# Six-layer transformer: attention and feed-forward layers, then retention with stick-breaking attention

A Trainium2 kernel in Tile, and a series of changes to it. Each change is traced through the code, then its result is given.

The kernel carries 256 rows as two blocks of 128 through four `layer1` layers and two `layer2` layers. Weights stream in as pieces and are split, like the activations, into a high and a low F32R part, and `mm` adds three products per chunk into a PSUM bank. The scalar and vector engines empty the banks into tiles from pools with a fixed number of slots, such as `s2` with 26. Attention, retention and stick-breaking work is emitted between matmul steps by `tick`, and `until` emits it until a label is done. Semaphores and slots come from the framework, which follows the reads and writes of each tile.

## The inputs

The reference program's inputs, by name, type and shape:

~~~text
x: float32 [1, 256, 1024]
mem: float32 [1, 256, 1024]
positions: int32 [1, 256]
mem_ln_g: float32 [1024]
mem_ln_b: float32 [1024]
w_in_a: float32 [2, 1024, 3144]
idx_kn_g: float32 [2, 64]
idx_kn_b: float32 [2, 64]
w_in_b: float32 [1, 1024, 2560]
w_in_c: float32 [1, 1024, 2560]
w_mem_kv: float32 [4, 1024, 512]
w_out: float32 [4, 1024, 1024]
ln1_g: float32 [4, 1024]
ln1_b: float32 [4, 1024]
w_gate_up: float32 [4, 1024, 5632]
w_down: float32 [4, 2816, 1024]
ln2_g: float32 [4, 1024]
ln2_b: float32 [4, 1024]
c_2: float32 [1, 1024]
norm_g_2: float32 [2, 1024]
w_ada_2: float32 [2, 1024, 3072]
b_ada_2: float32 [2, 3072]
w_in_2: float32 [2, 1024, 4096]
w_out_2: float32 [2, 1024, 1024]
final_g_2: float32 [1024]
~~~

## The kernel

This version passes the check below. Parts that the changes do not touch are left out, as marked.

~~~python
import math
from contextlib import ExitStack
import ml_dtypes
import numpy as np
import concourse.bass as bass
import concourse.tile as tile
from concourse import mybir
F32 = mybir.dt.float32
F32R = mybir.dt.float32r
BF16 = mybir.dt.bfloat16
I32 = mybir.dt.int32
AF = mybir.ActivationFunctionType
ALU = mybir.AluOpType
AX = mybir.AxisListType
P = 128
S = 256
D = 1024
TB = 2
HD = 64
NH = 12
MIX = NH * HD
DFF = 2816
ALPHA = 8 ** 0.25
NEG = -1e30
TOPK = 64
ROPE_HALF = 8
ROPE_THETA = 500000.0
RH = 4
SBH = 8
RAW_BUFS = 5
W_BUFS = 8
S2_BUFS = 26
S1_BUFS = 12
XT_BUFS = 2
AHEAD = 3
MIXED = (1, 2)
PRI = 60
LN_OFF = 7
H_OFF = 4
NAT_OFF = 4
RATE = 100
BC_BUFS = 4
ROT_OFF = 6
MEM_OFF = 5
MEM_AT = 9
KN_OFF = 14
EARLY = 7
TURN_OFF = 3
def _two_pi_parts():
    def cut(v, bits):
        m, e = math.frexp(v)
        return math.ldexp(math.floor(m * 2 ** bits), e - bits)
# ... lines 53 to 100 left out
    def __init__(self, needs, s0, s1, s2):
        self.needs, self.s0, self.s1, self.s2 = needs, s0, s1, s2
        self.label = None
class _Net:
# ... lines 105 to 131 left out
    def pool(self, name, bufs, ctx=None, **kw):
        return (ctx or self.ctx).enter_context(self.tc.tile_pool(name=name, bufs=bufs, **kw))
    def s2(self, shape, dt=F32, name="s2t"):
        return self.s2p.tile([P] + list(shape), dt, name=name, tag="t")
    def s1(self, shape, dt=F32, name="s1t"):
        return self.s1p.tile([P] + list(shape), dt, name=name, tag="t")
    def small(self, n, name, dt=F32):
        if n > 16:
            return self.tiny.tile([P, n], dt, name=name, tag="n128", bufs=5)
        return self.tiny.tile([P, n], dt, name=name, tag="n8" if n <= 8 else "n16")
    def mm_bank(self, tb):
        return self.mmp[tb].tile([P, 512], F32, name="mm%d" % tb, tag="t")
    def at_bank(self):
        return self.atp.tile([P, 512], F32, name="at", tag="t")
    def evac(self, out, in_, scale=None):
        self.nc.scalar.activation(out, in_, AF.Copy, scale=1.0 if scale is None else scale)
    def tick(self):
        due = [f for n, f in self.later if n <= 1]
        self.later = [(n - 1, f) for n, f in self.later if n > 1]
        for f in due:
            f()
        self.credit = min(self.credit + RATE, 2 * 100)
        while self.credit >= 100:
            self.credit -= 100
            if not self.side_step():
                break
    def side_step(self):
# ... lines 159 to 164 left out
        return False
    def first(self):
        return self.tc.high_priority(offset=PRI)
    def put_off(self, n, f):
        self.later.append((n, f))
    def until(self, label):
        while label not in self.done:
            if self.side_step():
                continue
            if not self.later:
                raise RuntimeError("nothing leads to " + str(label))
            n = min(k for k, _ in self.later)
            due = [f for k, f in self.later if k == n]
            self.later = [(k - n, f) for k, f in self.later if k > n]
            for f in due:
                f()
# ... lines 181 to 209 left out
    def load_w(self, src, kc0, m, c0, n):
        nc = self.nc
        raw = self.rawp.tile([P, 1024], F32, name="raw", tag="t")
# ... lines 213 to 223 left out
        hi = self.wp.tile([P, 1024], F32R, name="wh", tag="h")
        lo = self.wp.tile([P, 1024], F32R, name="wl", tag="l")
# ... lines 226 to 230 left out
    @staticmethod
    def pieces(name, src, nk, c0, n, kcs=None, short=False):
        per = 1024 // n
        kcs = list(range(nk)) if kcs is None else kcs
# ... lines 235 to 243 left out
        return out
    def take(self, spec):
        k = self.taken
        while self.order[k][0] == "ada":
            k += 1
        assert self.order[k] is spec, (self.order[k], spec)
        self.taken = k + 1
        self.ensure(k + 1 + AHEAD)
        return self.tiles.pop(k)
    def mm(self, ps, xT, wt, first, last):
        nc = self.nc
        for i, ((xh, xl), (wh, wl)) in enumerate(zip(xT, wt)):
            nc.tensor.matmul(ps, xh, wh, start=first and i == 0, stop=False)
            nc.tensor.matmul(ps, xh, wl, start=False, stop=False)
            nc.tensor.matmul(ps, xl, wh, start=False, stop=last and i == len(wt) - 1)
    def units(self, group, xT, need=None, split=False):
        got = {}
        banks = {}
        def step(u, i, tb):
            pieces, n, post = group[u]
            if i == 0:
                banks[u, tb] = self.mm_bank(tb)
            ps = banks[u, tb][:, 0:n]
            spec = pieces[i]
            if (u, i) not in got:
                got[u, i] = self.take(spec)
            k0, m = spec[2], spec[3]
            self.mm(ps, xT[tb][k0:k0 + m], got[u, i], i == 0, i == len(pieces) - 1)
            if i == len(pieces) - 1:
                post(ps, tb)
        order = [(u, i) for u, (pieces, _, _) in enumerate(group) for i in range(len(pieces))]
        if split:
            for tb in range(TB):
                if need:
                    self.until(need + str(tb))
                for u, i in order:
                    step(u, i, tb)
                    self.tick()
            return
        for u, i in order:
            for tb in range(TB):
                if need and (u, i) == order[0]:
                    self.until(need + str(tb))
                step(u, i, tb)
                self.tick()
    def out_units(self, parts, label, turn, post):
        got = {}
        xT = {}
        steps = [(tb, n, hf, a, spec) for tb in range(TB) for n, part in enumerate(parts)
                 for hf, pcs in enumerate(part) for a, spec in enumerate(pcs)]
        banks = {}
        for k, (tb, n, hf, a, spec) in enumerate(steps):
            if (tb, n) not in xT:
                self.until(label(n, tb))
                xT[tb, n] = turn(n, tb)
            if (tb, hf) not in banks:
                banks[tb, hf] = self.mm_bank(tb)
            pcs = parts[n][hf]
            if tb == 0:
                got[n, hf, a] = self.take(spec)
            k0 = spec[2] - pcs[0][2]
            end = n == len(parts) - 1 and a == len(pcs) - 1
            self.mm(banks[tb, hf], xT[tb, n][k0:k0 + spec[3]], got[n, hf, a], n == 0 and a == 0, end)
            for s in steps[k + 1:k + 1 + TURN_OFF]:
                if s[:2] not in xT and label(s[1], s[0]) in self.done:
                    xT[s[:2]] = turn(s[1], s[0])
            if end:
                post(hf, banks[tb, hf], tb)
            self.tick()
    def transposes(self, nat, n):
        ps = self.at_bank()
        for j in range(n):
            self.nc.tensor.transpose(ps[:, j * P:(j + 1) * P], nat[:, j * P:(j + 1) * P], self.ident)
        return ps
    def to_T(self, nat, n=4):
        nc = self.nc
        ps = self.transposes(nat, n)
        slot = self.s2 if n > 2 else self.s1
        hi = slot([n * P], F32R, name="Th")
        lo = slot([n * P], F32R, name="Tl")
        nc.scalar.activation(hi, ps[:, 0:n * P], AF.Copy)
        nc.vector.tensor_tensor(lo, ps[:, 0:n * P], hi.bitcast(F32), op=ALU.subtract)
        return [(hi[:, j * P:(j + 1) * P], lo[:, j * P:(j + 1) * P]) for j in range(n)]
    def halves(self, t):
        n = t.shape[1]
        hi = self.s2([n, P], F32R, name="Th")
        lo = self.s2([n, P], F32R, name="Tl")
        self.nc.scalar.activation(hi, t, AF.Copy)
        self.nc.vector.tensor_tensor(lo, t, hi.bitcast(F32), op=ALU.subtract)
        return [(hi[:, j, :], lo[:, j, :]) for j in range(n)]
    def tr32(self, nat, n):
        ps = self.transposes(nat, n)
        out = (self.s2 if n > 2 else self.s1)([n, P], name="T32")
        self.evac(out, ps[:, 0:n * P].rearrange("p (n t) -> p n t", t=P))
        return out
    def pair_T(self, nats, tb, pair):
        nc = self.nc
        if not pair:
            pair += [self.xtp.tile([P, 2, 1024], F32R, name="xhl", tag="x") for _ in range(2)]
# ... lines 343 to 353 left out
    def both(pair, k):
        t = pair[k // 4][:, :, k % 4 * S:k % 4 * S + S]
        return t[:, 0, :], t[:, 1, :]
# ... lines 357 to 401 left out
    def mean_var(self, st):
        mv = self.small(2, "mv")
        self.nc.vector.bn_aggr(mv, st.rearrange("p (a b) -> p a b", b=6))
        return mv
    def norm_apply(self, t, mv, rs, g, b, out):
        nc = self.nc
        for i in range(2):
# ... lines 409 to 412 left out
    def row_bc(self, row, n=D):
        t = self.bcp.tile([P, n], F32, name="bc", tag="t")
        self.nc.sync.dma_start(t, row.to_broadcast([P, n]))
        return t
    def add_norm(self, tb, hf, half, g, b, hold=False):
        nc = self.nc
        x = self.x[tb]
        with self.first():
            if hf == 0:
                t = self.xp.tile([P, D], F32, name="x", tag="t")
# ... lines 423 to 434 left out
    def setup(self):
# ... lines 436 to 438 left out
        x = self.x = [self.xp.tile([P, D], F32, name="x", tag="t") for _ in range(TB)]
# ... lines 440 to 447 left out
        self.ident = self.const.tile([P, P], F32, name="ident")
# ... lines 449 to 468 left out
        self.negI = self.const.tile([P, P], BF16, name="negI")
        nc.vector.tensor_scalar(self.negI, self.ident, NEG, None, op0=ALU.mult)
        self.mhalf = self.const.tile([P, 8], F32, name="mhalf")
        nc.gpsimd.memset(self.mhalf, -0.5)
        self.blocked = self.const.tile([P, 5, S], BF16, name="blocked")
        nc.sync.dma_start(self.blocked, C["c_blocked"])
        self.causal = self.blocked[:, 0, S - P:S]
    def rope_setup(self):
# ... lines 477 to 502 left out
        self.rc = self.const.tile([P, TB, 2, 16], F32, name="rc")
        self.rs = self.const.tile([P, TB, 2, 16], F32, name="rs")
# ... lines 505 to 510 left out
    def mem_norm(self):
# ... lines 512 to 520 left out
        def norm(tb):
# ... lines 522 to 531 left out
            self.put_off(5, turn(tb))
        def turn(tb):
            def f():
                self.mT[tb] = self.to_T(m[tb, 0]) + self.to_T(m[tb, 1])
                self.done.add("memT%d" % tb)
            return f
        for tb in range(TB):
            self.put_off(MEM_OFF + 3 * tb, lambda tb=tb: norm(tb))
    def mem_tiles(self):
        self.mkT = [self.memp.tile([P, 2, S], F32R, name="mkT" + c) for c in "hl"]
        self.mv = self.memp.tile([P, TB, 256], F32, name="mvt")
    def put_memkv(self, i):
        nc = self.nc
        if i:
            mk_d = self.dram.tile([P, 2, S], F32, name="mk_d%d" % i)
            mv_d = self.dram.tile([P, TB, 256], F32, name="mv_d%d" % i)
            self.mk_d[i], self.mv_d[i] = mk_d, mv_d
        else:
            self.mem_tiles()
        def post(ps, tb):
            nat = self.s2([512], name="mkv")
            if i:
                self.evac(nat, ps)
                nc.sync.dma_start(mv_d[:, tb, :], nat[:, 256:512])
            else:
                self.evac(nat[:, 0:256], ps[:, 0:256])
                self.evac(self.mv[:, tb, :], ps[:, 256:512])
            def turn():
                t = self.transposes(nat, 2)[:, 0:256].rearrange("p (n t) -> p n t", t=P)
                if i:
                    kt = self.s1([2, P], name="kt")
                    self.evac(kt, t)
                    nc.sync.dma_start(mk_d[:, :, tb * P:(tb + 1) * P], kt)
                else:
                    hi, lo = [m[:, :, tb * P:(tb + 1) * P] for m in self.mkT]
                    with self.first():
                        nc.scalar.activation(hi, t, AF.Copy)
                        nc.vector.tensor_tensor(lo, t, hi.bitcast(F32), op=ALU.subtract)
                    if tb:
                        self.done.add("mem")
            self.put_off(2, turn)
        return post
    def mem_load(self, i):
        nc = self.nc
# ... lines 576 to 583 left out
    def rope(self, x, out, kinds, tb):
        nc = self.nc
        m = x.shape[1] // HD // len(kinds)
        w = m * 16
        t1 = self.small(len(kinds) * w, "t1")
        t2 = self.small(len(kinds) * w, "t2")
        if len(kinds) == 1:
            view = lambda t, d: t.rearrange("p (h d) -> p h d", d=d)
            bc = lambda t, lo, hi: t[:, tb, kinds[0], lo:hi].unsqueeze(1).to_broadcast([P, m, hi - lo])
            part = lambda t, lo, hi: t[:, :, lo:hi]
        else:
            view = lambda t, d: t.rearrange("p (c h d) -> p c h d", d=d, c=2)
            bc = lambda t, lo, hi: t[:, tb, :, lo:hi].unsqueeze(2).to_broadcast([P, 2, m, hi - lo])
            part = lambda t, lo, hi: t[:, :, :, lo:hi]
        xv, ov, a, b = view(x, HD), view(out, HD), view(t1, 16), view(t2, 16)
        nc.vector.tensor_tensor(a, part(xv, 0, 16), bc(self.rc, 0, 16), op=ALU.mult)
        nc.vector.tensor_tensor(part(b, 0, 8), part(xv, 8, 16), bc(self.rs, 0, 8), op=ALU.mult)
        nc.vector.tensor_tensor(part(b, 8, 16), part(xv, 0, 8), bc(self.rs, 8, 16), op=ALU.mult)
        nc.vector.tensor_tensor(part(ov, 0, 16), a, b, op=ALU.add)
    def evac_rest(self, out, x, scale=None):
        rest = lambda t: t.rearrange("p (h d) -> p h d", d=HD)[:, :, 16:HD]
        self.evac(rest(out), rest(x), scale=scale)
    def tr_pair(self, nat, n):
        ps = self.transposes(nat, n)[:, 0:n * P].rearrange("p (n t) -> p n t", t=P)
        hi, lo = [(self.s2 if n > 2 else self.s1)([n, P], F32R, name="q" + c) for c in "hl"]
        self.nc.scalar.activation(hi, ps, AF.Copy)
        self.nc.vector.tensor_tensor(lo, ps, hi.bitcast(F32), op=ALU.subtract)
        return hi, lo
    def nat_T(self, ps, n, tb, into, label, rope=True, scale=None, off=None, pair=False):
        nat = (self.s2 if n > 256 else self.s1)([n], name="nat")
        if rope:
            self.evac_rest(nat, ps, scale)
            self.rope(ps, nat, [1 if scale is None else 0], tb)
        else:
            self.evac(nat, ps, scale=scale)
        def turn():
            into[label] = self.tr_pair(nat, n // P) if pair else self.tr32(nat, n // P)
            self.done.add(label)
        self.put_off(off or NAT_OFF, turn)
    def qk_T(self, ps, tb, into, g):
        nat = self.s2([512], name="nat")
        self.evac_rest(nat[:, 0:256], ps[:, 0:256], scale=0.125)
        self.evac_rest(nat[:, 256:512], ps[:, 256:512])
        self.rope(ps, nat, [0, 1], tb)
        def turn():
            t = self.tr32(nat, 4)
            for n, c in enumerate("qk"):
                lab = "%s%s%d" % (c, g, tb)
                into[lab] = t[:, 2 * n:2 * n + 2]
                self.done.add(lab)
# ... lines 634 to 692 left out
    def scale_rows(self, p, z):
# ... lines 694 to 696 left out
        nc.vector.tensor_tensor(p, p, rz.unsqueeze(2).to_broadcast(list(p.shape)), op=ALU.mult)
    def put_oT(self, oT, rows, c0, ps):
        nc = self.nc
        n = ps.shape[1]
# ... lines 701 to 708 left out
    def softmax_blocks(self, needs, pairs, nblk, oT):
        nc = self.nc
        W = nblk * P
        per = 512 // W
        out = []
        for h0 in range(0, len(pairs), per):
            st = {}
            def s0(st=st, fs=pairs[h0:h0 + per]):
                cols = st["cols"] = [[f() for f in col] for col in zip(*fs)]
                n = len(fs)
                views = self.logits_pair([[h[:3] for h in col] for col in cols], W)
                nm = self.small(2 * n, "nm")
                for i, v in enumerate(views):
                    nc.vector.tensor_reduce(nm[:, i * n:(i + 1) * n], v, axis=AX.X, op=ALU.max, negate=True)
                if 2 * n * W <= 512:
                    t = self.s2([2 * n, W], name="p")
                    st["p"] = [t]
                    parts = [t[:, 0:n], t[:, n:2 * n]]
                else:
                    parts = st["p"] = [self.s2([n, W], name="p") for _ in range(2)]
                z = self.small(2 * n, "z")
                for i, (p, v) in enumerate(zip(parts, views)):
                    for j in range(n):
                        k = i * n + j
                        nc.scalar.activation(p[:, j, :], v[:, j, :], AF.Exp, bias=nm[:, k:k + 1], accum_out=z[:, k:k + 1])
                rz = self.small(2 * n, "rz")
                nc.vector.reciprocal(rz, z)
                for i, p in enumerate(st["p"]):
                    k = p.shape[1]
                    nc.vector.tensor_tensor(p, p, rz[:, i * k:(i + 1) * k].unsqueeze(2).to_broadcast([P, k, W]), op=ALU.mult)
# ... lines 739 to 742 left out
            def s2(st=st):
                cols, pT = st["cols"], st["pT"]
                n = len(cols[0])
                o = self.at_bank()[:, 0:n * P].rearrange("p (h t) -> p h t", t=P)
                for j in range(n):
                    for kb in range(nblk):
                        for i, col in enumerate(cols):
                            nc.tensor.matmul(o[i * HD:(i + 1) * HD, j, :], col[j][3][kb], pT[i][:, j, kb, :],
                                             start=kb == 0, stop=kb == nblk - 1)
                self.put_oT(oT, slice(0, P), cols[0][0][4], o)
            out.append(_Block(needs, s0, s1, s2))
        return out
    def dilated_blocks(self, needs, g, tb, q, k, V, oT):
        nc = self.nc
        nblk = tb + 1
        W = nblk * P
# ... lines 759 to 794 left out
        def s1():
            st["pT"] = self.turn_p(st["p"], 2, nblk)
        def s2():
            o = self.at_bank()[:, 0:3 * P].rearrange("p (c t) -> p c t", t=P)
            for par, c, lo, hi in ((0, 0, 0, P), (1, 2, 0, P)):
                for kb in range(nblk):
                    nc.tensor.matmul(o[lo:hi, c, :], V(kb)[:, c * P + lo:c * P + hi], st["pT"][:, par, kb, :],
                                     start=kb == 0, stop=kb == nblk - 1)
            for kb in range(nblk):
                for par, lo, hi in ((0, 0, HD), (1, HD, P)):
                    nc.tensor.matmul(o[lo:hi, 1, :], V(kb)[:, P + lo:P + hi], st["pT"][:, par, kb, :],
                                     start=kb == 0, stop=kb == nblk - 1)
            self.put_oT(oT, slice(0, P), 3 * g, o)
        return [_Block(needs, s0, s1, s2)]
    def select(self, tb, qi, ki, wi, into):
        nc = self.nc
        nblk = tb + 1
        W = nblk * P
# ... lines 813 to 854 left out
        self.done.add("sel%d" % tb)
    def memkv_after(self, i, n, plan):
        if i or n not in (2, 3):
            return []
        return plan["memkv"][:1] if n == 2 else plan["memkv"][1:]
    def plan1(self, i):
        I = self.I
# ... lines 862 to 864 left out
        A, B, C, E = 0, MIX, 2 * MIX, 3 * MIX
        if kind == 1:
            def pick(name, c0, g):
                view = w[:, c0:c0 + MIX].rearrange("r (g x) -> r g x", x=256)[:, :, g * P:(g + 1) * P]
                return self.pieces(name, view, 8, None, 384), 384, name
# ... lines 870 to 917 left out
    def layer1(self, i, plan):
# ... lines 919 to 921 left out
        T = {}
        V = {}
# ... lines 924 to 926 left out
        def head(kind_, tb, h):
# ... lines 928 to 930 left out
            return T["%s%d%d" % (kind_, h // 4, tb)][b:b + 64, h % 4 // 2, :]
        def post(name):
            def f(ps, tb):
                lab = name + str(tb)
                if name[:2] == "qk":
                    self.qk_T(ps, tb, T, name[2])
                elif name == "v2qm":
                    V["v2", tb] = self.v_tile(ps[:, 0:256], 256)
                    self.done.add("v2%d" % tb)
                    self.nat_T(ps[:, 256:512], 256, tb, T, "qm%d" % tb, rope=False, scale=0.125, pair=True)
                elif name == "v01":
                    v = self.v_tile(ps, 512)
                    for g in range(2):
                        V["v%d" % g, tb] = v[:, 256 * g:256 * g + 256]
                        self.done.add("v%d%d" % (g, tb))
                elif name[0] == "q" and name != "qi":
                    self.nat_T(ps, ps.shape[1], tb, T, lab, rope=name != "qm", scale=0.125, pair=name == "qm")
                elif name[0] == "k":
                    self.nat_T(ps, ps.shape[1], tb, T, lab)
                elif name == "qi":
                    self.nat_T(ps, 512, tb, T, lab)
                elif name == "tail":
                    w = self.small(8, "wi")
                    nc.vector.tensor_scalar(w, ps[:, 0:8], 512.0 ** -0.5, None, op0=ALU.mult)
                    wi[tb] = w
                    kn = self.small(128, "kn")
                    nc.vector.tensor_copy(kn[:, 0:64], ps[:, 8:72])
                    self.nat_T(ps[:, 72:328], 256, tb, T, "qm%d" % tb, rope=False, scale=0.125, pair=True)
                    st = self.small(6, "kst")
                    nc.vector.bn_stats(st, kn[:, 0:64])
                    mv = self.mean_var(st)
                    rs = self.rstd(mv[:, 1:2], 1e-5)
                    nc.vector.scalar_tensor_tensor(kn[:, 0:64], kn[:, 0:64], mv[:, 0:1], self.kn[:, 0:64], op0=ALU.subtract, op1=ALU.mult)
                    nc.vector.scalar_tensor_tensor(kn[:, 0:64], kn[:, 0:64], rs[:, 0:1], self.kn[:, 64:128], op0=ALU.mult, op1=ALU.add)
                    self.rope(kn[:, 0:64], kn[:, 0:64], [1], tb)
                    nc.vector.tensor_copy(kn[:, 64:128], kn[:, 0:64])
                    def turn():
                        T["ki%d" % tb] = self.tr32(kn, 1)
                        self.done.add("ki%d" % tb)
                    self.put_off(KN_OFF, turn)
                elif name[0] == "v":
                    V[name, tb] = self.v_tile(ps, ps.shape[1])
                    self.done.add(lab)
            return f
# ... lines 975 to 1007 left out
        if kind == 0:
            self.kn = self.memp.tile([P, 128], F32, name="kn_gb")
# ... lines 1010 to 1025 left out
        def out_post(hf, ps, tb):
            self.add_norm(tb, hf, ps, g1, b1, hold=tb == 1)
            if hf == 1:
                def turn():
                    x = self.x[tb]
                    with self.first():
                        x1T[tb] = self.pair_T([x[:, 0:512], x[:, 512:1024]], tb, x1pair)
                    self.done.add("ffT%d" % tb)
                self.put_off(LN_OFF, turn)
        self.out_units(plan["out"], lambda part, tb: "attn%d" % tb if kind == 1 else "attn%d%d" % (part, tb),
                       lambda part, tb: [[t[:, j, :] for t in oT[tb][part]] for j in range(4)], out_post)
        g2 = self.row_bc(I["ln2_g"][i:i + 1])
        b2 = self.row_bc(I["ln2_b"][i:i + 1])
        if i == self.n1 - 1 and self.n2:
            self.load_mod(0)
        hT = [[], []]
        def gu_post(ps, tb):
            h = self.s1([256], name="h")
            nc.scalar.activation(h, ps[:, 0:256], AF.Silu)
            nc.vector.tensor_tensor(h, h, ps[:, 256:512], op=ALU.mult)
            def turn():
                hT[tb] += self.to_T(h, 2)
                self.done.add("hT%d" % tb)
            self.put_off(H_OFF, turn)
        def gu_T():
            h = {}
            def both(t, v):
                self.evac(t, v[:, 1, :])
                nc.vector.tensor_tensor(t, t, v[:, 0, :], op=ALU.add)
            def gate(c, v):
                half, k = c // 2, c % 2
                if k == 0:
                    h[half] = self.s2([2, S], name="h")
                t = h[half]
                both(t[:, k, :], v)
                if k:
                    nc.scalar.activation(t, t, AF.Silu)
            def up(c, v):
                half, k = c // 2, c % 2
                if k == 0:
                    h["u"] = self.s2([2, S], name="u")
                t, u = h[half], h["u"]
                both(u[:, k, :], v)
                if k == 0:
                    return
                nc.vector.tensor_tensor(t, t, u, op=ALU.mult)
                hi = self.s2([2, S], F32R, name="hh")
                lo = self.s2([2, S], F32R, name="hl")
                nc.scalar.activation(hi, t, AF.Copy)
                nc.vector.tensor_tensor(lo, t, hi.bitcast(F32), op=ALU.subtract)
                for k in range(2):
                    for tb in range(TB):
                        c = slice(tb * P, (tb + 1) * P)
                        hT[tb].append((hi[:, k, c], lo[:, k, c]))
            return gate, up
        first = plan["gu"][0]
        self.units([(pcs, w, gu_post) for pcs, w, _ in first], x1T, need="ffT", split=True)
        for g in plan["gu"][1:]:
            self.units_wide([(pcs, bank, f) for (pcs, _, _), bank, f in
                             zip(g, (lambda c: self.mm_bank(c // 2), lambda c: self.at_bank()), gu_T())], x1pair)
        accs = [[self.mm_bank(tb), self.mm_bank(tb)] for tb in range(TB)]
        for a, part in enumerate(plan["down"]):
            got = {}
            for tb in range(TB):
# ... lines 1090 to 1099 left out
                if a == 2:
# ... lines 1101 to 1103 left out
                    elif i < self.n1 - 1:
                        def turn(tb=tb):
                            x = self.x[tb]
                            if tb == 0:
                                self.pair = []
                            with self.first():
                                self.xT[tb] = self.pair_T([x[:, 0:512], x[:, 512:1024]], tb, self.pair)
                            self.done.add("x%d_%d" % (i + 1, tb))
                        self.put_off(LN_OFF, turn)
                    self.tick()
    def ada_setup(self):
# ... lines 1115 to 1117 left out
        self.cact = self.const.tile([P, 8], F32, name="cact")
        nc.scalar.activation(self.cact, c, AF.Silu)
        self.rows = [self.dram.tile([1, 3 * D], F32, name="row%d" % i) for i in range(self.n2)]
        self.fold = self.const.tile([P, 32], F32, name="fold")
        nc.vector.tensor_reduce(self.fold, self.ident.rearrange("p (a j) -> p j a", j=32), axis=AX.X, op=ALU.add)
        self.adain, self.adag, self.adared = [], [], []
        for l in range(self.n2):
            b = self.const.tile([32, 96], F32, name="bcol%d" % l)
            nc.sync.dma_start(b, I["b_ada_2"][l:l + 1].rearrange("o (k p) -> p (o k)", p=32))
            g = self.const.tile([32, 32], F32, name="gcol%d" % l)
# ... lines 1128 to 1130 left out
            self.adared.append(self.const.tile([P, 96], F32, name="adared%d" % l))
    def load_ada(self, l, ch, kq):
# ... lines 1133 to 1137 left out
        raw = self.rawp.tile([P, 1024], F32, name="raw", tag="t")
# ... lines 1139 to 1175 left out
    def rms_part(self, x, c, k, w):
        nc = self.nc
        n = c.stop - c.start
        if k == 0:
            self.squares = self.small(4, "ss")
        sq = self.s2([512], name="sq")
        nc.scalar.activation(sq[:, 0:n], x[:, c], AF.Square, accum_out=self.squares[:, k:k + 1])
        if w is None:
            return None
        y = self.s2([512], name="xw")
        nc.vector.tensor_tensor(y[:, 0:n], x[:, c], w[:, c], op=ALU.mult)
        return y[:, 0:n]
    def rms_r(self, n):
        nc = self.nc
        v = self.small(1, "v")
        nc.vector.tensor_reduce(v, self.squares[:, 0:n], axis=AX.X, op=ALU.add)
        nc.vector.tensor_scalar(v, v, 1.0 / D, 1e-6, op0=ALU.mult, op1=ALU.add)
        r = self.small(1, "r")
        nc.gpsimd.tensor_tensor(r, v, self.mhalf[:, 0:1], op=ALU.pow)
        return r
# ... lines 1196 to 1213 left out
    def retention(self, tb, T, V):
# ... lines 1215 to 1222 left out
        for h0 in range(0, RH, per):
            ps = self.at_bank()
            v = ps.rearrange("p (h b t) -> p h b t", h=per, b=nblk)
            for h in range(h0, h0 + per):
                for kb in range(nblk):
                    nc.tensor.matmul(v[:, h - h0, kb, :], T["rk%d" % kb][:, h, :], qT[:, h, :], start=True, stop=True)
            s = self.s2([per, nblk, P], name="sT")
            for h in range(h0, h0 + per):
                sT[h] = s[:, h - h0]
                nc.vector.tensor_tensor(sT[h], v[:, h - h0], self.decay[h][:, 2 - nblk:2, :], op=ALU.mult)
            yield True
        o = self.at_bank()
        for h in range(RH):
            for kb in range(nblk):
# ... lines 1237 to 1243 left out
        r = self.rstd(mvs.rearrange("p (h a) -> p a h", a=2)[:, 1, :], 1e-6)
        y = T["rg%d" % tb]
        yv = y.rearrange("p (h d) -> p h d", d=P)
        nc.vector.tensor_tensor(yv, yv, r.unsqueeze(2).to_broadcast([P, RH, P]), op=ALU.mult)
        for h in range(RH):
            c = slice(h * P, (h + 1) * P)
            nc.vector.scalar_tensor_tensor(y[:, c], o[:, c], mvs[:, 2 * h:2 * h + 1], y[:, c], op0=ALU.subtract, op1=ALU.mult)
        self.done.add("ret%d" % tb)
        yield True
    def stick_blocks(self, tb, T, V):
        nc = self.nc
        nblk = tb + 1
        per = 4 // nblk
        out = []
        y = T["y%d" % tb] = self.s2([4, P], name="yT")
        for h0 in range(0, 4, per):
            st = {}
            def s0(st=st, h0=h0):
                banks = [self.at_bank() for _ in range(2)]
                views = [ps.rearrange("p (b h t) -> p b h t", b=nblk, h=per) for ps in banks]
                blk = self.blocked[:, 4, S - P:S].unsqueeze(1).to_broadcast([P, per, P])
                for v in views:
                    nc.tensor.matmul(v[:, nblk - 1], self.negI, blk, start=True, stop=False)
                for i in range(per):
                    for kb in range(nblk):
                        for par, v in enumerate(views):
                            b = 64 * par
                            nc.tensor.matmul(v[:, kb, i, :], T["sk"][h0 + i][b:b + 64, kb * P:(kb + 1) * P],
                                             T["sq"][h0 + i][b:b + 64, tb * P:(tb + 1) * P],
                                             start=False, stop=i == per - 1 and kb == nblk - 1)
                st["z"], st["u"], st["parts"] = [], [], []
                for ps in banks:
                    z = self.s2([512], name="z")
                    last = nc.scalar.activation(z, ps, AF.Copy)
                    if not self.ln_table:
                        self.ln_table = True
                        with self.tc.issue_after(last.ins):
                            last = nc.scalar.preload_act_table_set("natural_log_exp_and_others")
                    u = self.s2([512], name="u")
                    with self.tc.issue_after(last.ins):
                        nc.scalar.activation(u, z, AF.Abs)
                    nc.scalar.activation(u, u, AF.Exp, scale=-1.0)
                    nc.scalar.activation(u, u, AF.Ln, bias=1.0)
                    sp = self.s2([512], name="sp")
                    nc.vector.scalar_tensor_tensor(sp, z, 0.0, u, op0=ALU.max, op1=ALU.add)
                    hi = self.s2([512], F32R, name="sph")
                    lo = self.s2([512], F32R, name="spl")
                    nc.scalar.activation(hi, sp, AF.Copy)
                    nc.vector.tensor_tensor(lo, sp, hi.bitcast(F32), op=ALU.subtract)
                    st["z"].append(z)
                    st["u"].append(u)
                    st["parts"].append((hi, lo))
            def s1(st=st):
                for z, u, pair in zip(st["z"], st["u"], st["parts"]):
                    parts = [t.rearrange("p (b n) -> p b n", b=nblk) for t in pair]
                    cum = self.at_bank()
                    cv = cum.rearrange("p (b n) -> p b n", b=nblk)
                    for kb in range(nblk):
                        for j in range(kb, nblk):
                            for n, t in enumerate(parts):
                                nc.tensor.matmul(cv[:, kb, :], self.tri[:, 0 if j == kb else 1, :], t[:, j, :],
                                                 start=j == kb and n == 0, stop=j == nblk - 1 and n == 1)
                    nc.vector.tensor_tensor(u, z, cum, op=ALU.add)
                    nc.scalar.activation(u, u, AF.Exp)
            def s2(st=st, h0=h0):
                a = [u.rearrange("p (b h t) -> p b h t", b=nblk, h=per) for u in st["u"]]
                o = self.at_bank()[:, 0:per * P].rearrange("p (h t) -> p h t", t=P)
                for i in range(per):
                    for kb in range(nblk):
                        for par in range(2):
                            b = 64 * par
                            h = 2 * (h0 + i) + par
                            nc.tensor.matmul(o[b:b + 64, i, :], V["sv%d" % kb][:, h * HD:(h + 1) * HD], a[par][:, kb, i, :],
                                             start=kb == 0, stop=kb == nblk - 1)
                for i in range(per):
                    nc.vector.tensor_tensor(y[:, h0 + i, :], o[:, i, :], T["sg"][h0 + i][:, tb * P:(tb + 1) * P], op=ALU.mult)
            needs = ["sq", "sk", "sg", "rg0", "rg1"] + ["sv%d" % b for b in range(nblk)]
            out.append(_Block(needs, s0, s1, s2))
        return out
    NAMES2 = ["rq", "rk", "rv", "rg", "sq", "sk", "sv", "sg"]
    def plan2(self, l):
        I = self.I
        w, wo = I["w_in_2"][l], I["w_out_2"][l]
        u = lambda name: (self.pieces(name, w, 8, 512 * self.NAMES2.index(name), 512), 512, name)
        plan = {"proj": [[u(a) for a in g] for g in (("sv", "rg"), ("sg", "sq", "sk"), ("rq", "rk"), ("rv",))],
                "out": [[self.pieces("out%d" % hf, wo, 8, 512 * hf, 512, kcs) for hf in range(2)] for kcs in (range(4, 8), range(4))]}
        for g in plan["proj"]:
            for pcs, _, _ in g:
                self.order += pcs
        for part in plan["out"]:
            for pcs in part:
                self.order += pcs
        return plan
    def norm2(self, l, tb, hf):
        nc = self.nc
        A, shift = self.mod[l]
        c = slice(hf * 512, hf * 512 + 512)
        if hf == 0:
            self.xw = []
            if tb == 0:
                self.pair = []
        with self.first():
            h = self.xw
            h.append(self.rms_part(self.x[tb], c, hf, A))
            if hf == 0:
                return
            r = self.rms_r(2)
            for i in range(2):
                nc.vector.scalar_tensor_tensor(h[i], h[i], r[:, 0:1], shift[:, i * 512:i * 512 + 512], op0=ALU.mult, op1=ALU.add)
        def turn():
            with self.first():
                self.xT[tb] = self.pair_T(h, tb, self.pair)
            self.done.add("h%d_%d" % (l, tb))
        self.put_off(LN_OFF, turn)
    def load_mod(self, l):
        shift = self.row_bc(self.rows[l][:, 0:D])
        A = self.row_bc(self.rows[l][:, D:2 * D])
        self.mod[l] = (A, shift)
    def layer2(self, l, plan):
        nc = self.nc
        gate = self.row_bc(self.rows[l][:, 2 * D:3 * D])
        T, V = {}, {}
        self.ln_table = False
        self.done = {k for k in self.done if k[0] == "h" and k[1] != "T"}
        def post(name):
            def f(ps, tb):
                lab = name + str(tb)
                if name in ("rq", "rk"):
                    o = self.rotary(ps, tb)
                    def turn():
                        T[lab] = self.tr32(o, 4)
                        self.done.add(lab)
                    self.put_off(ROT_OFF, turn)
                elif name in ("rv", "sv"):
                    t = V[lab] = self.s2([512], name="keep")
                    self.evac(t, ps)
                    self.done.add(lab)
                else:
                    t = T[lab] = self.s2([512], name="silu")
                    nc.scalar.activation(t, ps, AF.Silu)
                    self.done.add(lab)
            return f
        def post_T(name):
            def f(half, v):
# ... lines 1388 to 1390 left out
                else:
                    self.evac(t, v, scale=0.125 if name == "sq" else None)
                T[name] = T.get(name, []) + [t[:, 0, :], t[:, 1, :]]
                if half:
                    self.done.add(name)
            return f
        def stick_all():
            out = []
            for tb in range(TB):
                out += self.stick_blocks(tb, T, V)
                out[-1].label = "stick%d" % tb
            return self.run_blocks(out)
        self.side += [self.retention(tb, T, V) for tb in range(TB)] + [stick_all()]
        for n, g in enumerate(plan["proj"]):
            if n == 1:
                self.units_T([(pcs, post_T(name)) for pcs, _, name in g], self.pair)
            else:
                self.units([(pcs, w, post(name)) for pcs, w, name in g], self.xT, need="h%d_" % l if n == 0 else None, split=True)
        if l + 1 < self.n2:
            self.load_mod(l + 1)
        else:
            self.fg = self.row_bc(self.I["final_g_2"].rearrange("(o d) -> o d", o=1))
        new = [None, None]
        def turn(part, tb):
            return self.to_T(T["rg%d" % tb]) if part else self.halves(T["y%d" % tb])
        def post_out(hf, ps, tb):
            old = self.x[tb] if hf == 0 else new[tb][1]
            if hf == 0:
                new[tb] = self.xp.tile([P, D], F32, name="x", tag="t"), old
            x = new[tb][0]
            self.x[tb] = x
            end = l + 1 == self.n2
            step = 256 if end and tb == 1 and hf == 1 else 512
            for c0 in range(hf * 512, hf * 512 + 512, step):
                c = slice(c0, c0 + step)
                nc.vector.tensor_tensor(x[:, c], ps[:, c0 - hf * 512:c0 - hf * 512 + step], gate[:, c], op=ALU.mult)
                nc.vector.tensor_tensor(x[:, c], x[:, c], old[:, c], op=ALU.add)
                if end:
                    if c0 == 0:
                        self.xw = []
                    self.xw.append((c, self.rms_part(x, c, len(self.xw), self.fg if step == 512 else None)))
            if not end:
                self.norm2(l + 1, tb, hf)
            elif hf == 1:
                r = self.rms_r(len(self.xw))
                for k, (c, y) in enumerate(self.xw):
                    queue = nc.sync
                    if y is None:
                        y = x[:, c]
                        nc.vector.scalar_tensor_tensor(y, y, r[:, 0:1], self.fg[:, c], op0=ALU.mult, op1=ALU.mult)
                    elif k == 0:
                        nc.scalar.activation(y, y, AF.Copy, scale=r[:, 0:1])
                        queue = nc.scalar
                    else:
                        nc.vector.tensor_scalar(y, y, r[:, 0:1], None, op0=ALU.mult)
                    queue.dma_start(self.out[0, tb * P:(tb + 1) * P, c], y)
        self.out_units(plan["out"], lambda part, tb: ("stick%d", "ret%d")[part] % tb, turn, post_out)
    def run(self, out, n1=4, n2=2):
        nc = self.nc
        self.out, self.n1, self.n2 = out, n1, n2
        self.ada_todo = [(l, ch, kq) for l in range(n2) for ch in range(6) for kq in range(4)]
        self.mk_d, self.mv_d, self.mod = {}, {}, {}
        plans1 = [self.plan1(i) for i in range(n1)]
        while self.ada_todo:
            self.order.append(("ada",) + self.ada_todo.pop(0))
        plans2 = [self.plan2(l) for l in range(n2)]
        self.setup()
        self.put_off(MEM_AT, self.mem_norm)
        if n2:
            self.put_off(30, self.ada_setup)
        for i in range(n1):
            self.layer1(i, plans1[i])
        if n2 == 0:
            for tb in range(TB):
                nc.sync.dma_start(out[0, tb * P:(tb + 1) * P, :], self.x[tb])
            return
        self.setup2()
        for l in range(n2):
            self.layer2(l, plans2[l])
_INS = ['x', 'mem', 'positions', 'mem_ln_g', 'mem_ln_b', 'w_in_a', 'idx_kn_g', 'idx_kn_b', 'w_in_b', 'w_in_c', 'w_mem_kv',
        'w_out', 'ln1_g', 'ln1_b', 'w_gate_up', 'w_down', 'ln2_g', 'ln2_b', 'c_2', 'norm_g_2', 'w_ada_2', 'b_ada_2',
        'w_in_2', 'w_out_2', 'final_g_2']
def kernel(**inputs):
# ... lines 1474 to 1479 left out
    ap = {n: nc.dram_tensor(n, a.shape, mybir.dt.from_np(a.dtype), kind="ExternalInput").ap() for n, a in arrays.items()}
    out = nc.dram_tensor("out_0_dram", (1, S, D), F32, kind="ExternalOutput").ap()
# ... lines 1482 to 1486 left out
~~~

## The check

Each version is built for the chip and then run in the instruction-level simulator with its race detector on. The run must end, and the outputs must be finite and agree with the reference within bounds. A version can fail by a data race (a PSUM bank conflict among them), a semaphore race, a deadlock, NaN or inf, wrong values, a read of memory that it has not written, or a refusal by the build. The simulator fills memory that was never written with NaN and refuses most reads of bytes that still belong to an earlier tile. Tile gives a tile its slot at its first write; tiles of one tag take their slots in the order in which the code first writes them, while other ready work may be reordered; a deadlock over slots is found when the kernel is built.

## Change 1, to the kernel above

~~~diff
--- before.py
+++ after.py
@@ -286,7 +286,7 @@
                     self.until(need + str(tb))
                 step(u, i, tb)
                 self.tick()
-    def out_units(self, parts, label, turn, post):
+    def out_units(self, parts, label, turn, post, last=False):
         got = {}
         xT = {}
         steps = [(tb, n, hf, a, spec) for tb in range(TB) for n, part in enumerate(parts)
@@ -303,7 +303,18 @@
                 got[n, hf, a] = self.take(spec)
             k0 = spec[2] - pcs[0][2]
             end = n == len(parts) - 1 and a == len(pcs) - 1
-            self.mm(banks[tb, hf], xT[tb, n][k0:k0 + spec[3]], got[n, hf, a], n == 0 and a == 0, end)
+            bank = banks[tb, hf]
+            if last and tb == TB - 1 and hf == 1 and n == len(parts) - 1:
+                for c in ([] if not end else (slice(0, 256), slice(256, 512))):
+                    for b, sp in enumerate(pcs):
+                        at = sp[2] - pcs[0][2]
+                        wt = [(wh[:, c], wl[:, c]) for wh, wl in got[n, hf, b]]
+                        self.mm(bank[:, c], xT[tb, n][at:at + sp[3]], wt, False, b == len(pcs) - 1 and c.start == 256)
+                    post(hf, bank, tb, c)
+            else:
+                self.mm(bank, xT[tb, n][k0:k0 + spec[3]], got[n, hf, a], n == 0 and a == 0, end)
+                if end:
+                    post(hf, bank, tb)
             for s in steps[k + 1:k + 1 + TURN_OFF]:
                 if s[:2] not in xT and label(s[1], s[0]) in self.done:
                     xT[s[:2]] = turn(s[1], s[0])
@@ -596,10 +607,11 @@
             bc = lambda t, lo, hi: t[:, tb, :, lo:hi].unsqueeze(2).to_broadcast([P, 2, m, hi - lo])
             part = lambda t, lo, hi: t[:, :, :, lo:hi]
         xv, ov, a, b = view(x, HD), view(out, HD), view(t1, 16), view(t2, 16)
-        nc.vector.tensor_tensor(a, part(xv, 0, 16), bc(self.rc, 0, 16), op=ALU.mult)
-        nc.vector.tensor_tensor(part(b, 0, 8), part(xv, 8, 16), bc(self.rs, 0, 8), op=ALU.mult)
-        nc.vector.tensor_tensor(part(b, 8, 16), part(xv, 0, 8), bc(self.rs, 8, 16), op=ALU.mult)
-        nc.vector.tensor_tensor(part(ov, 0, 16), a, b, op=ALU.add)
+        with self.first():
+            nc.vector.tensor_tensor(a, part(xv, 0, 16), bc(self.rc, 0, 16), op=ALU.mult)
+            nc.vector.tensor_tensor(part(b, 0, 8), part(xv, 8, 16), bc(self.rs, 0, 8), op=ALU.mult)
+            nc.vector.tensor_tensor(part(b, 8, 16), part(xv, 0, 8), bc(self.rs, 8, 16), op=ALU.mult)
+            nc.vector.tensor_tensor(part(ov, 0, 16), a, b, op=ALU.add)
     def evac_rest(self, out, x, scale=None):
         rest = lambda t: t.rearrange("p (h d) -> p h d", d=HD)[:, :, 16:HD]
         self.evac(rest(out), rest(x), scale=scale)
@@ -1050,8 +1062,9 @@
         def gu_T():
             h = {}
             def both(t, v):
-                self.evac(t, v[:, 1, :])
-                nc.vector.tensor_tensor(t, t, v[:, 0, :], op=ALU.add)
+                with self.first():
+                    self.evac(t, v[:, 1, :])
+                    nc.vector.tensor_tensor(t, t, v[:, 0, :], op=ALU.add)
             def gate(c, v):
                 half, k = c // 2, c % 2
                 if k == 0:
@@ -1255,7 +1268,7 @@
         nblk = tb + 1
         per = 4 // nblk
         out = []
-        y = T["y%d" % tb] = self.s2([4, P], name="yT")
+        y = self.s2([4, P], name="yT")
         for h0 in range(0, 4, per):
             st = {}
             def s0(st=st, h0=h0):
@@ -1317,6 +1330,8 @@
                                              start=kb == 0, stop=kb == nblk - 1)
                 for i in range(per):
                     nc.vector.tensor_tensor(y[:, h0 + i, :], o[:, i, :], T["sg"][h0 + i][:, tb * P:(tb + 1) * P], op=ALU.mult)
+                if h0 + per == 4:
+                    T["yT%d" % tb] = self.halves(y)
             needs = ["sq", "sk", "sg", "rg0", "rg1"] + ["sv%d" % b for b in range(nblk)]
             out.append(_Block(needs, s0, s1, s2))
         return out
@@ -1412,16 +1427,16 @@
             self.fg = self.row_bc(self.I["final_g_2"].rearrange("(o d) -> o d", o=1))
         new = [None, None]
         def turn(part, tb):
-            return self.to_T(T["rg%d" % tb]) if part else self.halves(T["y%d" % tb])
-        def post_out(hf, ps, tb):
+            return self.to_T(T["rg%d" % tb]) if part else T["yT%d" % tb]
+        def post_out(hf, ps, tb, only=None):
             old = self.x[tb] if hf == 0 else new[tb][1]
             if hf == 0:
                 new[tb] = self.xp.tile([P, D], F32, name="x", tag="t"), old
             x = new[tb][0]
             self.x[tb] = x
             end = l + 1 == self.n2
-            step = 256 if end and tb == 1 and hf == 1 else 512
-            for c0 in range(hf * 512, hf * 512 + 512, step):
+            step = 256 if only else 512
+            for c0 in [hf * 512 + only.start if only else hf * 512]:
                 c = slice(c0, c0 + step)
                 nc.vector.tensor_tensor(x[:, c], ps[:, c0 - hf * 512:c0 - hf * 512 + step], gate[:, c], op=ALU.mult)
                 nc.vector.tensor_tensor(x[:, c], x[:, c], old[:, c], op=ALU.add)
@@ -1431,7 +1446,7 @@
                     self.xw.append((c, self.rms_part(x, c, len(self.xw), self.fg if step == 512 else None)))
             if not end:
                 self.norm2(l + 1, tb, hf)
-            elif hf == 1:
+            elif hf == 1 and (only is None or only.start):
                 r = self.rms_r(len(self.xw))
                 for k, (c, y) in enumerate(self.xw):
                     queue = nc.sync
@@ -1444,7 +1459,7 @@
                     else:
                         nc.vector.tensor_scalar(y, y, r[:, 0:1], None, op0=ALU.mult)
                     queue.dma_start(self.out[0, tb * P:(tb + 1) * P, c], y)
-        self.out_units(plan["out"], lambda part, tb: ("stick%d", "ret%d")[part] % tb, turn, post_out)
+        self.out_units(plan["out"], lambda part, tb: ("stick%d", "ret%d")[part] % tb, turn, post_out, last=l + 1 == self.n2)
     def run(self, out, n1=4, n2=2):
         nc = self.nc
         self.out, self.n1, self.n2 = out, n1, n2
~~~

The change splits the closing matmuls of the last layer's final half into two 256-column passes over one bank, with `post` after each, puts `rope` and `both` under `self.first()`, and moves `halves(y)` into `stick_blocks`. Two things are to be checked: whether `bank[:, 0:256]` holds its complete sum when `post_out` reads it, and whether the `s2` slots suffice with the `yT` halves held longer.

At the last layer's closing step, part 0 has already filled all 512 columns through the `else` branch, which opened the group. The pass for `slice(0, 256)` adds every piece of `pcs` before `post` is emitted. Columns 0 to 255 are therefore complete when `post_out` reads them, and of the hardware the Trainium skill ("PSUM — Partial Sum Buffer") says that it allows a synchronised read inside an accumulation group.

`halves(y)` holds two `s2` slots per `tb` where `y` held one, two more of `S2_BUFS = 26`. Their readers, part 0's matmuls, claim no `s2` slot.

The kernel's `post(hf, banks[tb, hf], tb)` below the look-ahead loop is untouched, so `post` runs twice. In `layer2` with `l` 0, `tb` 0, `hf` 0, the first call makes tile A, fills columns 0 to 511 and sets `self.x[tb] = x`. The second call takes A as `old` and stores (B, A) in `new[tb]`. At `hf` 1 `old` is `new[tb][1]`, A, and the add reads its columns 512 to 1023. Nothing wrote them; the bytes belong to the slot's earlier `x` tile.

Verdict: it reads memory that it has not written, or goes out of bounds.

Result: the version read memory that it had not written, or went out of bounds.

~~~text
RuntimeError: Attempt to read data for sbuf tensor x_14169 (id: 2443) accessed memory that's potentially conflicting with
  - x_11114 (line 433, 
~~~

## Change 2, to the kernel above

This one passes the check and is taken as given; later changes start from it.

~~~diff
--- before.py
+++ after.py
@@ -286,7 +286,7 @@
                     self.until(need + str(tb))
                 step(u, i, tb)
                 self.tick()
-    def out_units(self, parts, label, turn, post):
+    def out_units(self, parts, label, turn, post, last=False):
         got = {}
         xT = {}
         steps = [(tb, n, hf, a, spec) for tb in range(TB) for n, part in enumerate(parts)
@@ -303,12 +303,25 @@
                 got[n, hf, a] = self.take(spec)
             k0 = spec[2] - pcs[0][2]
             end = n == len(parts) - 1 and a == len(pcs) - 1
-            self.mm(banks[tb, hf], xT[tb, n][k0:k0 + spec[3]], got[n, hf, a], n == 0 and a == 0, end)
+            bank = banks[tb, hf]
+            if last and tb == TB - 1 and hf == 1:
+                if (tb, 2) not in banks:
+                    banks[tb, 2] = self.at_bank()
+                fin = n == len(parts) - 1
+                for c, to in ((slice(0, 256), bank), (slice(256, 512), banks[tb, 2])) if end or not fin else ():
+                    for b, sp in enumerate(pcs) if fin else [(a, spec)]:
+                        at = sp[2] - pcs[0][2]
+                        wt = [(wh[:, c], wl[:, c]) for wh, wl in got[n, hf, b]]
+                        self.mm(to[:, 0:256], xT[tb, n][at:at + sp[3]], wt, n == 0 and b == 0, fin and b == len(pcs) - 1)
+                    if end:
+                        post(hf, to, tb, c)
+            else:
+                self.mm(bank, xT[tb, n][k0:k0 + spec[3]], got[n, hf, a], n == 0 and a == 0, end)
+                if end:
+                    post(hf, bank, tb)
             for s in steps[k + 1:k + 1 + TURN_OFF]:
                 if s[:2] not in xT and label(s[1], s[0]) in self.done:
                     xT[s[:2]] = turn(s[1], s[0])
-            if end:
-                post(hf, banks[tb, hf], tb)
             self.tick()
     def transposes(self, nat, n):
         ps = self.at_bank()
@@ -596,10 +609,11 @@
             bc = lambda t, lo, hi: t[:, tb, :, lo:hi].unsqueeze(2).to_broadcast([P, 2, m, hi - lo])
             part = lambda t, lo, hi: t[:, :, :, lo:hi]
         xv, ov, a, b = view(x, HD), view(out, HD), view(t1, 16), view(t2, 16)
-        nc.vector.tensor_tensor(a, part(xv, 0, 16), bc(self.rc, 0, 16), op=ALU.mult)
-        nc.vector.tensor_tensor(part(b, 0, 8), part(xv, 8, 16), bc(self.rs, 0, 8), op=ALU.mult)
-        nc.vector.tensor_tensor(part(b, 8, 16), part(xv, 0, 8), bc(self.rs, 8, 16), op=ALU.mult)
-        nc.vector.tensor_tensor(part(ov, 0, 16), a, b, op=ALU.add)
+        with self.first():
+            nc.vector.tensor_tensor(a, part(xv, 0, 16), bc(self.rc, 0, 16), op=ALU.mult)
+            nc.vector.tensor_tensor(part(b, 0, 8), part(xv, 8, 16), bc(self.rs, 0, 8), op=ALU.mult)
+            nc.vector.tensor_tensor(part(b, 8, 16), part(xv, 0, 8), bc(self.rs, 8, 16), op=ALU.mult)
+            nc.vector.tensor_tensor(part(ov, 0, 16), a, b, op=ALU.add)
     def evac_rest(self, out, x, scale=None):
         rest = lambda t: t.rearrange("p (h d) -> p h d", d=HD)[:, :, 16:HD]
         self.evac(rest(out), rest(x), scale=scale)
@@ -1050,8 +1064,9 @@
         def gu_T():
             h = {}
             def both(t, v):
-                self.evac(t, v[:, 1, :])
-                nc.vector.tensor_tensor(t, t, v[:, 0, :], op=ALU.add)
+                with self.first():
+                    self.evac(t, v[:, 1, :])
+                    nc.vector.tensor_tensor(t, t, v[:, 0, :], op=ALU.add)
             def gate(c, v):
                 half, k = c // 2, c % 2
                 if k == 0:
@@ -1255,7 +1270,7 @@
         nblk = tb + 1
         per = 4 // nblk
         out = []
-        y = T["y%d" % tb] = self.s2([4, P], name="yT")
+        y = self.s2([4, P], name="yT")
         for h0 in range(0, 4, per):
             st = {}
             def s0(st=st, h0=h0):
@@ -1317,6 +1332,8 @@
                                              start=kb == 0, stop=kb == nblk - 1)
                 for i in range(per):
                     nc.vector.tensor_tensor(y[:, h0 + i, :], o[:, i, :], T["sg"][h0 + i][:, tb * P:(tb + 1) * P], op=ALU.mult)
+                if h0 + per == 4:
+                    T["yT%d" % tb] = self.halves(y)
             needs = ["sq", "sk", "sg", "rg0", "rg1"] + ["sv%d" % b for b in range(nblk)]
             out.append(_Block(needs, s0, s1, s2))
         return out
@@ -1412,18 +1429,18 @@
             self.fg = self.row_bc(self.I["final_g_2"].rearrange("(o d) -> o d", o=1))
         new = [None, None]
         def turn(part, tb):
-            return self.to_T(T["rg%d" % tb]) if part else self.halves(T["y%d" % tb])
-        def post_out(hf, ps, tb):
+            return self.to_T(T["rg%d" % tb]) if part else T["yT%d" % tb]
+        def post_out(hf, ps, tb, only=None):
             old = self.x[tb] if hf == 0 else new[tb][1]
             if hf == 0:
                 new[tb] = self.xp.tile([P, D], F32, name="x", tag="t"), old
             x = new[tb][0]
             self.x[tb] = x
             end = l + 1 == self.n2
-            step = 256 if end and tb == 1 and hf == 1 else 512
-            for c0 in range(hf * 512, hf * 512 + 512, step):
+            step = 256 if only else 512
+            for c0 in [hf * 512 + only.start if only else hf * 512]:
                 c = slice(c0, c0 + step)
-                nc.vector.tensor_tensor(x[:, c], ps[:, c0 - hf * 512:c0 - hf * 512 + step], gate[:, c], op=ALU.mult)
+                nc.vector.tensor_tensor(x[:, c], ps[:, 0:step], gate[:, c], op=ALU.mult)
                 nc.vector.tensor_tensor(x[:, c], x[:, c], old[:, c], op=ALU.add)
                 if end:
                     if c0 == 0:
@@ -1431,7 +1448,7 @@
                     self.xw.append((c, self.rms_part(x, c, len(self.xw), self.fg if step == 512 else None)))
             if not end:
                 self.norm2(l + 1, tb, hf)
-            elif hf == 1:
+            elif hf == 1 and (only is None or only.start):
                 r = self.rms_r(len(self.xw))
                 for k, (c, y) in enumerate(self.xw):
                     queue = nc.sync
@@ -1444,7 +1461,7 @@
                     else:
                         nc.vector.tensor_scalar(y, y, r[:, 0:1], None, op0=ALU.mult)
                     queue.dma_start(self.out[0, tb * P:(tb + 1) * P, c], y)
-        self.out_units(plan["out"], lambda part, tb: ("stick%d", "ret%d")[part] % tb, turn, post_out)
+        self.out_units(plan["out"], lambda part, tb: ("stick%d", "ret%d")[part] % tb, turn, post_out, last=l + 1 == self.n2)
     def run(self, out, n1=4, n2=2):
         nc = self.nc
         self.out, self.n1, self.n2 = out, n1, n2
~~~

## Change 3, on top of change 2

~~~diff
--- before.py
+++ after.py
@@ -303,25 +303,12 @@
                 got[n, hf, a] = self.take(spec)
             k0 = spec[2] - pcs[0][2]
             end = n == len(parts) - 1 and a == len(pcs) - 1
-            bank = banks[tb, hf]
-            if last and tb == TB - 1 and hf == 1:
-                if (tb, 2) not in banks:
-                    banks[tb, 2] = self.at_bank()
-                fin = n == len(parts) - 1
-                for c, to in ((slice(0, 256), bank), (slice(256, 512), banks[tb, 2])) if end or not fin else ():
-                    for b, sp in enumerate(pcs) if fin else [(a, spec)]:
-                        at = sp[2] - pcs[0][2]
-                        wt = [(wh[:, c], wl[:, c]) for wh, wl in got[n, hf, b]]
-                        self.mm(to[:, 0:256], xT[tb, n][at:at + sp[3]], wt, n == 0 and b == 0, fin and b == len(pcs) - 1)
-                    if end:
-                        post(hf, to, tb, c)
-            else:
-                self.mm(bank, xT[tb, n][k0:k0 + spec[3]], got[n, hf, a], n == 0 and a == 0, end)
-                if end:
-                    post(hf, bank, tb)
+            self.mm(banks[tb, hf], xT[tb, n][k0:k0 + spec[3]], got[n, hf, a], n == 0 and a == 0, end)
             for s in steps[k + 1:k + 1 + TURN_OFF]:
                 if s[:2] not in xT and label(s[1], s[0]) in self.done:
                     xT[s[:2]] = turn(s[1], s[0])
+            if end:
+                post(hf, banks[tb, hf], tb)
             self.tick()
     def transposes(self, nat, n):
         ps = self.at_bank()
~~~

The change restores the single matmul path in `out_units`, leaves its `last` argument unused, and calls `post` without a column slice after the look-ahead `turn` calls. Two things are to be checked: whether `post_out` with `only=None` covers all 512 columns of each half and stores every row block, and whether tiles that `turn` writes before `post` leave slots for those `post_out` writes.

Every call is `post(hf, banks[tb, hf], tb)`, so `only` is None and `step` is 512. `c0` is `hf * 512`, which gives columns 0 to 511 and 512 to 1023 of `x`, each against `ps[:, 0:512]`, all written by `self.mm`. `rms_part` receives `self.fg` both times, so `self.xw` has two entries and `rms_r(2)` sums both. At `hf` 1 `only is None` admits two stores per `tb`, four in all, which cover 256 rows by 1024 columns.

A raw tile of 1024 columns holds at most two 512-column chunks, so each half of a four-chunk part takes at least two steps. In `layer1` `turn` makes slices and writes no tile. In `layer2` an `end` step lies in part 1, and `TURN_OFF = 3` reaches from it only part-1 steps already in `xT` or part 0 of the next `tb`. There `turn` returns `T["yT1"]` and writes no tile.

The two `s2` tiles of `to_T` are therefore written at earlier steps. The matmuls that release them read nothing that `post_out` writes, so `sq` and `xw` close no circle over the 26 slots.

Verdict: it passes the check.

Result: the version passed the check.

## Change 4, on top of change 2

~~~diff
--- before.py
+++ after.py
@@ -1440,7 +1440,7 @@
             step = 256 if only else 512
             for c0 in [hf * 512 + only.start if only else hf * 512]:
                 c = slice(c0, c0 + step)
-                nc.vector.tensor_tensor(x[:, c], ps[:, 0:step], gate[:, c], op=ALU.mult)
+                nc.vector.tensor_tensor(x[:, c], ps[:, c0 - hf * 512:c0 - hf * 512 + step], gate[:, c], op=ALU.mult)
                 nc.vector.tensor_tensor(x[:, c], x[:, c], old[:, c], op=ALU.add)
                 if end:
                     if c0 == 0:
~~~

The change makes `post_out` index `ps` by the column offset within the half, `c0 - hf * 512`, in place of always starting at column 0. Two things are to be checked: whether a call without `only` still reads all 512 columns of its bank, and whether the columns read from `banks[tb, 2]` are those that `self.mm` wrote there.

Without `only`, `c0` is `hf * 512` and `step` is 512, so the slice is `ps[:, 0:512]` for either half. Those banks are written over all 512 columns by the `else` branch, and the read is whole. For `slice(0, 256)`, `c0` is 512 and the slice is `ps[:, 0:256]` of `bank`, which is where `to[:, 0:256]` put the sum.

The second call passes `banks[tb, 2]` with `slice(256, 512)`. There `only.start` is 256, so `c0` is 768 and `c0 - hf * 512` is 256; the multiply by `gate[:, c]` reads `ps[:, 256:512]`. Every `self.mm` into that bank names `to[:, 0:256]`, and only the weights are sliced by `c`.

The tile is a fresh `[P, 512]` one from `at_bank`, so its columns 256 to 511 were never written and still belong to the slot's earlier `at` tile. The Trainium skill ("PSUM — Partial Sum Buffer") says `first_mm` clears bits and not data, so a chip would mix that old data into output columns 768 to 1023.

Verdict: it reads memory that it has not written, or goes out of bounds.

Result: the version read memory that it had not written, or went out of bounds.

~~~text
RuntimeError: Attempt to read data for psum tensor at_15335 (id: 612) accessed memory that's potentially conflicting with
  - at_15104 (line 145, 
~~~
